# A change to a kernel

A Trainium2 kernel in raw Bass. Each change is traced through the code before it is run; then its result is given, and at the end why.

## The inputs

From the reference program:

~~~python
D_MODEL = 1024
BATCH = 1
SEQ = 512
DEPTH = 1
DEC_BATCH = 8
DEC_SEQ = 8
PAST_LEN = 1024
PAGE_SIZE = 128
HEAD_DIM = 64
MIX_WIDTH = D_MODEL
GROUP_WIDTH = MIX_WIDTH // 4
N_GROUP_HEADS = GROUP_WIDTH // HEAD_DIM
H_RWKV = N_GROUP_HEADS
H_FOX = N_GROUP_HEADS
H_MOBA = N_GROUP_HEADS
H_SB = N_GROUP_HEADS
H_ATT = H_FOX + H_MOBA + H_SB
RWKV_DECAY_RANK = 64
RWKV_A_RANK = 64
RWKV_GATE_RANK = 128
N_RWKV_COLS = 3 * GROUP_WIDTH + RWKV_DECAY_RANK + RWKV_A_RANK + RWKV_GATE_RANK
N_IN = N_RWKV_COLS + 3 * H_ATT * HEAD_DIM + H_FOX
D_FF = 4 * D_MODEL
MOBA_BLOCK = 256
MOBA_TOPK = 3
Q_BLOCK = 128
MOBA_Q_BLOCK = 64
RMS_EPS = 1e-6
RWKV_GN_EPS = 64e-5
RWKV_DECAY_OFFSET = 0.5
FORGET_BIAS = 3.0
POOL_NUM = 5
POOL_DEN = 4
kernel_name = 'hybrid_rwkv7_fox_moba_stickbreaking_step'
~~~

The reference program's inputs, by name, type and shape:

~~~text
x_prompt: float32 [1, 512, 1024]
x_sample: float32 [8, 8, 1024]
cache_kv: float32 [1, 80, 128, 2, 12, 64]
cache_logf: float32 [1, 80, 128, 4]
state_wkv: float32 [1, 8, 4, 64, 64]
state_shift: float32 [1, 8, 1024]
page_table: int32 [8, 8]
attn_norm: float32 [1, 1024]
w_in: float32 [1, 1024, 3332]
rwkv_mu: float32 [1, 1024]
rwkv_w0: float32 [1, 256]
rwkv_w_up: float32 [1, 64, 256]
rwkv_a0: float32 [1, 256]
rwkv_a_up: float32 [1, 64, 256]
rwkv_g_up: float32 [1, 128, 256]
rwkv_k_k: float32 [1, 256]
rwkv_k_a: float32 [1, 256]
rwkv_r_k: float32 [1, 4, 64]
rwkv_gn_w: float32 [1, 256]
rwkv_gn_b: float32 [1, 256]
q_norm: float32 [1, 8, 64]
k_norm: float32 [1, 8, 64]
b_forget: float32 [1, 4]
w_out: float32 [1, 1024, 1024]
mlp_norm: float32 [1, 1024]
w_mlp_up: float32 [1, 1024, 4096]
w_mlp_down: float32 [1, 4096, 1024]
~~~

## The kernel

This version passes the check below. Parts that the changes do not touch are left out, as marked.

~~~python
from contextlib import ExitStack
import numpy as np
import concourse.bass as bass
from concourse import mybir
F32 = mybir.dt.float32
I32 = mybir.dt.int32
F32R = mybir.dt.float32r
ALU = mybir.AluOpType
ACT = mybir.ActivationFunctionType
AX = mybir.AxisListType
D = 1024
SEQ, DB, DT = 512, 8, 8
NS = DB * DT
T = SEQ + NS
PAST, PAGE = 1024, 128
# ... lines 16 to 18 left out
AW = H_ATT * HD
N_RW = 1024
DFF = 4 * D
KT = D // 128
CH = 64
NCH = T // CH
TILES = [(i * 128, 128) for i in range(4)] + [(SEQ, NS)]
# ... lines 26 to 31 left out
KEYS = PAST + NS
# ... lines 33 to 42 left out
N_RC = 2112
S_MASK, S_HB, S_IOTA, S_QBD = 0, 256, 512, 516
N_SC = S_QBD
NG_B = 4
A_FROM = 23
N_W = 3 * 4096 + 64
# ... lines 49 to 59 left out
    rc = np.zeros((128, N_RC), np.float32)
    same = q[:, None] // DT == t[None, :] // DT
    for at, keep in ((R_SU, q[:, None] < t[None, :]), (R_IU, q[:, None] <= t[None, :])):
# ... lines 63 to 88 left out
def build(nc, d, o):
    ctx = ExitStack()
    with ctx:
        def sb(name, shape, dt=F32):
            return ctx.enter_context(nc.sbuf_tensor(name, shape, dt))
        def sem(name):
            return ctx.enter_context(nc.semaphore(name))
        cst = sb("cst", [128, N_CST])
        with ExitStack() as early:
            rcL, prm0, VQL = (early.enter_context(nc.sbuf_tensor(n, shape, dt)) for n, shape, dt in (
                ("rcL", [128, N_RC], F32R), ("prm0", [128, N_PRM], F32), ("VQL", [128, 7680], F32R)))
        rc = sb("rc", [128, N_RC])
        prm = sb("prm", [128, N_PRM])
        VQ = sb("VQ", [128, 7680])
# ... lines 103 to 108 left out
        with ExitStack() as before:
            W, HM, QK, AR = (before.enter_context(nc.sbuf_tensor(n, shape, F32)) for n, shape in (
# ... lines 111 to 115 left out
        WL = sb("WL", [128, 2, 2048], F32R)
        Wraw = sb("Wraw", [128, 2, 2048])
        WH = sb("WH", [128, 2, 2048], F32R)
        h2L = sb("h2L", [128, 8, T], F32R)
        h2H = sb("h2H", [128, 8, T], F32R)
# ... lines 121 to 128 stand in the diff
        mixT = HM
        qT, kT = QK[:, 0:6, :], QK[:, 6:12, :]
        ring = VQ[:, 5 * AW:].rearrange("p (g t c) -> p g t c", g=2, t=5)
        x2 = VQ[:, 0:5 * D].rearrange("p (t c) -> p t c", t=5)
# ... lines 133 to 141 left out
        ARf = AR[:, :, :].rearrange("p a c -> p (a c)")
# ... lines 143 to 197 left out
        NP_ = 3
# ... lines 199 to 217 left out
        Z = [[ARf[:, at2 + x * KEYS:at2 + (x + 1) * KEYS] for x in range(3)], [Zw[:, 0, :], Zw[:, 1, :], X4[:, 0:KEYS]]]
        T1 = ARf[:, at1:at1 + KEYS]
        at3 = at2 + 3 * KEYS
        KTr = [KTw[:, c, :] for c in range(3)] + [ARf[:, at3:at3 + 512]]
        PTr = [ARf[:, a:a + 3 * 128] for a in (at3 + 512, at1 + KEYS, at1 + KEYS + 3 * 128)]
        assert at1 + KEYS + 6 * 128 <= 7 * 2 * T and at3 + 512 + 3 * 128 <= 16 * 2 * T
# ... lines 224 to 231 stand in the diff
        in_resid = sem("in_resid")
# ... lines 233 to 236 left out
        in_lf = sem("in_lf")
# ... lines 238 to 244 stand in the diff
        a_step = sem("a_step")
# ... lines 246 to 324 left out
        ys_ready = sem("ys_ready")
# ... lines 326 to 348 stand in the diff
        o_early = sem("o_early")
# ... lines 350 to 360 left out
        in_raw = [sem(f"in_raw{i}") for i in range(2)]
# ... lines 362 to 364 left out
        w_up = d["w_mlp_up"][0].rearrange("(k p) c -> p k c", p=128)
        w_dn = d["w_mlp_down"][0].rearrange("(k p) c -> p k c", p=128)
        QC = 384
        QH = QC // 2
# ... lines 369 to 380 left out
        def part(whole, i, low):
            cols = P_COLS[i][1]
            at = (i % 2) * (N_W // 2 + 32) + (0 if low else 8 * cols)
# ... lines 384 to 390 left out
        def piece_wait(eng, i):
            eng.wait_ge(in_w[i % 2], 16 * (i // 2 if i % 2 == 0 else i // 2 + 1))
# ... lines 393 to 401 left out
        out_raw = [rc[:, 0:2048], W[:, 64 + 2048:64 + 4096], Wraw[:, 0, :], Wraw[:, 1, :]]
        WRAW = 64 + 4096
# ... lines 404 to 433 stand in the diff
            return ((5, 3), (2, 7), (4, 6), (1, 5), (0, 3))[p][g]
        def o_taken(p):
# ... lines 436 to 443 stand in the diff
        def orows(name, i, c0, c1):
            t0, nr = TILES[i]
            if i < 4:
                return o[name + "_prompt"][t0:t0 + nr, c0:c1]
            return o[name + "_sample"][:, c0:c1]
        def pair(n, width=2 * 288):
            return PS[:, n * 1024:(n + 1) * 1024].rearrange("p (a t) -> p a t", a=2)[:, :, 0:width // 2]
        def page_at(eng, n):
            return bass.ds(eng.value_load(pt_sb[0:1, n:n + 1], min_val=0, max_val=d["cache_kv"].shape[1] - 1), 1)
        def halves(ap):
            return ap.rearrange("p (a t) -> p a t", a=2)
# ... lines 455 to 461 left out
        BY_ACT = {"Vt": (14, 1.0), "KQt": (15, 1.0), "BEt": (17, 1.0), "KEt": (18, 1.0), "T1": (9, 1.0),
# ... lines 463 to 471 left out
        UNITS = [(qt, j) for qt in range(3) for j in range(H_ATT // 2)] + [(3, j) for j in (0, 4, 1, 5, 2, 3)]
# ... lines 473 to 512 left out
        def page_wait(eng, kind, s):
            at = page_slot(kind, s)
            same = [x for x in PAGES[:PAGES.index((kind, s)) + 1] if page_slot(*x) == at]
            eng.wait_ge(in_page[at], 64 * len(same))
        def load_pages(eng, kind, s):
            at = page_slot(kind, s)
# ... lines 519 to 531 left out
            for bb in range(NG_B):
                src = d["cache_kv"][0, homes[bb], :, int(kind == "V"), :, :]
                eng.dma_start(ring4[at][:, bb, :], src.rearrange("n t h c -> (n t) (h c)")).then_inc(in_page[at], 64 // NG_B)
        def load_forgets(eng, first, landed):
            for n in range(first, DB * NPG, 2):
                b, p = divmod(n, NPG)
                eng.dma_start(Call[4 * b:4 * b + 4, p * PAGE:(p + 1) * PAGE],
                              d["logf_t"][page_at(eng, n), :, :].rearrange("n h t -> (n h) t")).then_inc(landed, 16)
# ... lines 540 to 545 left out
        def _(sp):
# ... lines 547 to 551 left out
            def load_piece(i):
                if i >= 2:
                    sp.wait_ge(*piece_used(i - 2))
# ... lines 555 to 567 stand in the diff
            load_piece(1)
            sp.dma_start(rc[:, 0:RC_KEPT], d["rc"][:, 0:RC_KEPT]).then_inc(in_rc, 16)
# ... lines 570 to 574 left out
            sp.dma_start(knorm, d["k_norm"].rearrange("l h d -> l (h d)").to_broadcast([128, 512])).then_inc(in_kn, 16)
# ... lines 576 to 578 left out
            sp.dma_start(rc[:, RC_KEPT:], d["rc"][:, RC_KEPT:]).then_inc(in_rc, 16)
# ... lines 580 to 605 left out
            for t in OUT_TILES:
                sp.dma_start(x2[0:TILES[t][1], t, :], xrows(t)).then_inc(in_resid, 16)
            for q in range(2):
                load_mlp(q)
# ... lines 610 to 619 stand in the diff
            sp.wait_ge(shift_out, 16 * 2)
        @block.gpsimd
        def _(pool):
# ... lines 623 to 625 left out
            for g in (2, 3):
                pool.wait_ge(qk_normed, 5 * (g + 1))
                for i, (t0, nr) in enumerate(TILES):
                    c0 = (g - 2) * QC
                    pool.dma_start(orows("kv", i, c0, c0 + QC), ring[0:nr, g % 2, i, :]).then_inc((k_out, k_out1)[g - 2], 16)
# ... lines 631 to 634 left out
            for i, (t0, nr) in enumerate(TILES):
                pool.dma_start(orows("kv", i, AW, 2 * AW).rearrange("n (h c) -> n h c", h=2),
                               ring[0:nr, :, i, :]).then_inc(stored, 16)
            pool.wait_ge(logf_ready, 1)
            for i, (t0, nr) in enumerate(TILES):
                pool.dma_start(orows("logf", i, 0, 4), logf[0:nr, 4 * i:4 * i + 4]).then_inc(stored, 16)
            pool.wait_ge(rw_done, 1)
            pool.dma_start(o["wkv_prompt"], X4[:, 3648:3776]).then_inc(stored, 16)
            pool.dma_start(o["wkv_sample"], X4[:, 0:1024]).then_inc(stored, 16)
# ... lines 644 to 649 stand in the diff
            pe.wait_ge(in_cst, 16)
            def turn_row(i):
                t0, nr = TILES[i]
# ... lines 653 to 662 left out
            def mm3(out, lhs, rhs, start, stop, skip=False):
                (lH, lL), (rH, rL) = lhs, rhs
                mm(out, lH, rH, start=start, stop=False, skip_group_check=skip)
                mm(out, lH, rL, start=False, stop=False, skip_group_check=skip)
                return mm(out, lL, rH, start=False, stop=stop, skip_group_check=skip)
            def normed(k, t):
                return HR[:, k, t], hL[k // 6][:, k % 6, t]
            def tile(g, t):
# ... lines 671 to 676 left out
                bank = (n % 4) * 512
# ... lines 678 to 1048 left out
            def output(p, i):
# ... lines 1050 to 1058 left out
                wH, wL = four(out_hi[i]), four(out_lo[i])
                for k in range(4):
                    kt = 4 * (i % 2) + k
# ... lines 1062 to 1108 left out
            def turn_normed(p):
# ... lines 1110 to 1121 stand in the diff
            for p in range(1, 5):
# ... lines 1123 to 1128 left out
            def up_part(f, a):
                q = f // 2
# ... lines 1131 to 1137 stand in the diff
                    mm(out, wH[:, k, c], h2L[:, k, t], start=False, stop=False)
                pe.wait_ge(w_lo, q + 1)
                for k in range(KT):
                    last = mm(out, wL[:, k, c], h2H[:, k, t], start=False, stop=(k == KT - 1))
# ... lines 1142 to 1206 stand in the diff
            def link(ins):
                steps[0] += 1
                ins.then_inc(a_step, 1)
                act.wait_ge(a_step, steps[0])
# ... lines 1211 to 1213 left out
            def row_deviation(i):
                t0, nr = TILES[i]
                act.wait_ge(in_x[i], 16)
                f(xs[0:nr, i, :], xin[0:nr, i, :], ACT.Square, accum_out=ssq[0:nr, i:i + 1]).then_inc(squares, 1)
                act.wait_ge(squares, i + 1)
                f(rstd[0:nr, i:i + 1], ssq[0:nr, i:i + 1], ACT.Sqrt, scale=1.0 / D, bias=eps[0:nr]).then_inc(std_ready, 1)
# ... lines 1220 to 1249 left out
            def take(g, t):
# ... lines 1251 to 1257 left out
                bank = (n % 4) * 512
# ... lines 1259 to 1421 left out
            def place_result(g):
# ... lines 1423 to 1425 left out
                for k in range(2):
                    for hf in range(2):
                        rows = slice(64 * hf, 64 * hf + 64)
                        dst = mixT[rows, 2 + k:8:2, c0:c0 + NG_B * DT].rearrange("p x (b q) -> p x b q", b=NG_B)
# ... lines 1430 to 1443 left out
            for what, i in ORDER:
# ... lines 1445 to 1478 left out
                    take_result(i)
# ... lines 1480 to 1500 stand in the diff
            def split_h2(p):
                t0, nr = TILES[OUT_TILES[p]]
                act.wait_ge(h2_f, p + 1)
                f(h2H[:, :, t0:t0 + nr], h2f[:, p % 2, :, 0:nr], ACT.Copy).then_inc(h2_hi, 1)
# ... lines 1505 to 1511 left out
            split_h2(2)
# ... lines 1513 to 1536 stand in the diff
            def link(ins):
                steps[0] += 1
                ins.then_inc(v_step, 1)
                dve.wait_ge(v_step, steps[0])
# ... lines 1541 to 1543 left out
            MUL, ADD, SUB, MAX, MIN = ALU.mult, ALU.add, ALU.subtract, ALU.max, ALU.min
# ... lines 1545 to 2087 left out
            def out_low(i):
                dve.wait_ge(o_hi, i)
                dve.wait_ge(o_ps, OUTS.index((0, 1)) + 1)
                tt(out_lo[i], out_raw[i], out_hi[i].bitcast(F32), SUB).then_inc(o_lo, 1)
# ... lines 2092 to 2095 left out
            dve.wait_ge(in_resid, 16 * 5)
            def add_product(x, bank, nr):
                if nr == 128:
                    return tt(x, x, PS[:, bank * 512:(bank + 1) * 512], ADD)
                tt(x[:, 0:256], x[:, 0:256], PS[0:NS, bank * 512:bank * 512 + 256], ADD)
                return tt(x[:, 256:512], x[:, 256:512], PS[64:64 + NS, bank * 512:bank * 512 + 256], ADD)
            def take_output(n):
                p, g = OUTS[n]
# ... lines 2104 to 2115 stand in the diff
                i = OUT_TILES[p]
                t0, nr = TILES[i]
                dve.wait_ge(x2_std, p + 1)
                link(recip(rstd[:, i:i + 1], rstd[:, i:i + 1]))
# ... lines 2120 to 2126 stand in the diff
                for k in (0, 4):
                    ins = tt(h[:, k:k + 4, :], PS[:, h2_at(p, k):h2_at(p, k) + 512].rearrange("p (k t) -> p k t", k=4)[:, :, 0:nr],
                             prm[:, C_MN + k:C_MN + k + 4].unsqueeze(2).to_broadcast([128, 4, nr]), MUL)
                ins.then_inc(h2_f, 1)
            def h2_low(p):
# ... lines 2132 to 2138 stand in the diff
            split_lo(0)
            scale_rows(0)
            take_output(5)
            split_lo(1)
# ... lines 2143 to 2152 left out
            h2_low(3)
# ... lines 2154 to 2175 stand in the diff
# ... lines 2176 to 2178 left out
    cst, rc, sc, pcst = constants()
# ... lines 2180 to 2193 left out
    arrays.update(cst=cst, rc=rc, sc=sc, pcst=pcst, prm=prm)
# ... lines 2195 to 2212 left out
~~~

## The check

Each version is built for the chip and then run in the instruction-level simulator with its race detector on. The run must end, and the outputs must be finite and agree with the reference within bounds. A version can fail by a data race, a semaphore race, a deadlock, NaN or inf, wrong values, a read of memory that it has not written, or a refusal by the build. The simulator fills memory that was never written with NaN and refuses most reads of bytes that still belong to an earlier tile. The race detector takes semaphore waits and drains, with what follows from them, as order. Queue order serves between TensorE's matmuls and transposes, except in the row-tile case below; on another engine it does not order a compute instruction's write after an earlier compute instruction's read, whatever the distance. It also counts as data races, when nothing orders them, two engines on one PSUM bank and 32-partition quadrant, reads included; two matmuls from different row tiles of one tiling mode into one bank and quadrant; and two Pool instructions in which different Q7 cores both read or both write the same 16 partitions, the cores being counted from each operand's start partition. A wait on an engine's compute instruction covers its earlier compute instructions. Most reads of SBUF or PSUM bytes last written under another tensor's name are refused, padding included.

## Change 1, to the kernel above

~~~diff
--- before.py
+++ after.py
@@ -121,8 +121,12 @@
         with ExitStack() as early:
             usR = early.enter_context(nc.sbuf_tensor("usR", [128, 36 * NS], F32R))
         us = sb("us", [128, 36, NS])
-        uH = sb("uH", [128, 16, T], F32R)
-        uL = sb("uL", [128, 16, T], F32R)
+        with ExitStack() as early:
+            Vf = early.enter_context(nc.sbuf_tensor("Vf", [128, 32, 288], F32))
+        VF = sb("VF", [128, 32, 288], F32R)
+        with ExitStack() as early:
+            Tf = early.enter_context(nc.sbuf_tensor("Tf", [128, 8, 1152], F32))
+        TF = sb("TF", [128, 8, 1152], F32R)
         PS = ctx.enter_context(nc.psum_tensor("PS", [128, 8 * 512], F32))
         ident = cst[:, K_ID:K_ID + 128]
         ones_head = cst[:, K_ONE:K_ONE + 128]
@@ -224,8 +228,24 @@
         Ys = X4[:, 2048 - AW:2048]
         X6 = VQ[:, 5 * D:]
         h2f = X6[:, 0:2048].rearrange("p (r k t) -> p r k t", r=2, k=8)
-        relu = X6[:, 0:2 * T].rearrange("p (r t) -> p r t", r=2)
-        uf = X6[:, 2 * T:4 * T].rearrange("p (r t) -> p r t", r=2)
+        yT = VQ[:, 0:8 * T].rearrange("p (d t) -> p d t", d=8)
+        relu = VQ[:, 8 * T:10 * T].rearrange("p (r t) -> p r t", r=2)
+        crossed = VQ[:, 8 * T + 288:8 * T + 864].rearrange("p (r t) -> p r t", r=2)
+        x2b = ARf[:, 9216:9216 + 5 * D].rearrange("p (t c) -> p t c", t=5)
+        P1c, U2, U3 = (rc[:, n * 288:(n + 1) * 288] for n in range(3))
+        S21 = rc[:, 864:864 + 1024]
+        B11, B21, B22 = range(3)
+        def u_block(p, which, low):
+            n = 6 * p + 2 * which + low
+            if n < 8:
+                return usR[:, n * 288:(n + 1) * 288]
+            if n < 14:
+                return VQL[:, 10 * T + (n - 8) * 288:10 * T + (n - 7) * 288]
+            if n < 22:
+                return (h2H, h2L)[(n - 14) // 4][:, (n - 14) % 4, 288:T]
+            return (WH, WL)[n - 22][:, 1, 1536:1536 + 288]
+        def u_sums(whole, p, low):
+            return whole[:, 8 * p + 4 * low:8 * p + 4 * low + 4, :]
         in_const = sem("in_const")
         in_cst = sem("in_cst")
         in_prm = sem("in_prm")
@@ -238,7 +258,6 @@
         in_lfp = sem("in_lfp")
         in_lora = sem("in_lora")
         in_kn = sem("in_kn")
-        dn_used = sem("dn_used")
         y_stored = sem("y_stored")
         stored = sem("stored")
         v_step = sem("v_step")
@@ -326,23 +345,27 @@
         yt_ps = sem("yt_ps")
         yt_ev = sem("yt_ev")
         o_ps = sem("o_ps")
-        o_ev = sem("o_ev")
+        resid_ev = sem("resid_ev")
         x2_ssq = sem("x2_ssq")
         x2_std = sem("x2_std")
         x2s_ready = sem("x2s_ready")
-        h2_ps = sem("h2_ps")
-        h2_ready = sem("h2_ready")
+        turned = sem("turned")
+        v_split = sem("v_split")
         u_ps = sem("u_ps")
-        u_ev = sem("u_ev")
-        u_relu = sem("u_relu")
+        u_act = sem("u_act")
         u_hi = sem("u_hi")
-        u_lo = sem("u_lo")
+        u_dve = sem("u_dve")
         h2_f = sem("h2_f")
         h2_hi = sem("h2_hi")
         w_hi = sem("w_hi")
         w_lo = sem("w_lo")
-        y_ps = sem("y_ps")
-        y_ready = sem("y_ready")
+        s_sum = sem("s_sum")
+        s_hi = sem("s_hi")
+        s_lo = sem("s_lo")
+        g_ps = sem("g_ps")
+        x2_home = nc.dram_tensor("x2_home", [T, D], F32, kind="Internal").ap()
+        x_copied = sem("x_copied")
+        c_sum = sem("c_sum")
         in_wp = [sem(f"in_wp{i}") for i in range(3)]
         in_wo = [sem(f"in_wo{i}") for i in range(4)]
         in_up = [sem(f"in_up{i}") for i in range(2)]
@@ -404,30 +427,62 @@
         out_lo = [None, WL[:, 0, :]] + [WR[:, WRAW + i * 2048:WRAW + (i + 1) * 2048] for i in range(2)]
         out_hi = [None, WH[:, 1, :], usR[:, 0:2048], WH[:, 0, :]]
         OUT_TILES = (4, 2, 3, 0, 1)
-        mlp = []
-        for half in range(2):
-            mlp += [w_up[:, :, half * 2048 + g * 256:][:, :, 0:256] for g in range(8)]
-            mlp += [w_dn[:, half * 16 + g * 4:half * 16 + g * 4 + 4, n * 512:(n + 1) * 512]
-                    for n in range(2) for g in range(4)]
-        NM = len(mlp)
+        NR = 4
+        N_T = 4
+        NQ = 8 * NR - 4
+        NM = NQ + 4
+        def quad_kind(i):
+            r, x = divmod(i + 4, 8)
+            return ("up" if x < 4 else "down"), r, x % 4
+        def mlp_half(q, h):
+            kind, r, j = quad_kind(q - 4) if q >= 4 else ("up", 0, q)
+            if kind == "up":
+                return w_up[:, 4 * h:4 * h + 4, (4 * r + j) * 256:(4 * r + j + 1) * 256]
+            return w_dn[:, 8 * r + h:8 * r + 8:2, j * 256:(j + 1) * 256]
         FIRST_UP = [(14336, 16384), (4608, 6656)]
         def mlp_place(ring, q):
-            k = 8 if q % 16 < 8 else 4
             if q >= 2:
-                return ring[:, q % 2, :].rearrange("p (k c) -> p k c", k=k)
+                return ring[:, q % 2, :].rearrange("p (k c) -> p k c", k=8)
             at = FIRST_UP[q][int(ring is WH)]
             if ring is Wraw:
                 ap = ARf[:, at:at + 2048]
             else:
-                whole = (uH if at < 9216 else uL)[:, :, :].rearrange("p a t -> p (a t)")
+                whole = (VF if at < 9216 else TF)[:, :, :].rearrange("p a t -> p (a t)")
                 ap = whole[:, at % 9216:at % 9216 + 2048]
-            return ap.rearrange("p (k c) -> p k c", k=k)
-        def mlp_used(q):
-            half, g = divmod(q, 16)
-            if g < 8:
-                return u_ps, 16 * half + 2 * (g + 1)
-            n, g = divmod(g - 8, 4)
-            return (dn_used, 6 * half + 3 * n + g + 1) if g < 3 else (y_ps, 5 * (2 * half + n + 1))
+            return ap.rearrange("p (k c) -> p k c", k=8)
+        def pair_used(i, p):
+            return g_ps, 7 * i + (2, 4, 6, 7)[p]
+        def pair_free(i, p):
+            return pair_used(i - 1, p) if i else (u_ps, 6 + p // 2 * 2)
+        def relu_at(f):
+            return f + f // 2 + 1
+        def squared(n):
+            return 3 * n + 3 if n < 4 else 9 + n
+        def copied(i):
+            return sum(2 - (quad_kind(x)[0] == "down" and quad_kind(x)[1] > 0) for x in range(i))
+        def form(ring, n):
+            return ring[:, n // 4, (n % 4) * 512:(n % 4 + 1) * 512].rearrange("p (k c) -> p k c", k=4)
+        def form_pair(ring, p):
+            return ring[:, p // 2, (p % 2) * 1024:(p % 2 + 1) * 1024].rearrange("p (f k c) -> p f k c", f=2, k=4)
+        def raw_block(q, i, j):
+            return mlp_place(Wraw, q)[:, 4 * j:4 * j + 4, i * 128:(i + 1) * 128]
+        def raw_pair(i, p):
+            if p == 1:
+                return S21.rearrange("p (f k c) -> p f k c", f=2, k=4)
+            return mlp_place(Wraw, i + 4)[:, 2 * p:2 * p + 4, :].rearrange("p k (f c) -> p f k c", f=2)
+        def raw_landed(eng, q):
+            eng.wait_ge(in_raw[q % 2], 32 * (q // 2))
+        def quad_bank(i, n):
+            return 4 * (i % 2) + n
+        def bank288(i, n):
+            return PS[:, quad_bank(i, n) * 512:quad_bank(i, n) * 512 + 288]
+        def pair_no(i):
+            kind, r, j = quad_kind(i)
+            return 4 * r + j
+        def h2_block(whole, j, a):
+            return whole[:, 4 * j:4 * j + 4, a * 288:(a + 1) * 288]
+        def t_block(whole, n):
+            return whole[:, n, :].rearrange("p (k t) -> p k t", k=4)
         OUTS = [(1, 0), (2, 0), (0, 1), (0, 0), (3, 0), (1, 1), (2, 1), (3, 1), (4, 1), (4, 0)]
         MIX = (4, 5, 6, 7, 0, 1, 2, 3)
         def o_bank(p, g):
@@ -436,8 +491,6 @@
             return max(OUTS.index((p, g)) for g in range(2)) + 1
         def h2_at(p, k):
             return ((5, 3), (2, 7), (4, 6), (1, 5), (2, 4))[p][k // 4] * 512 + (k % 4) * 128
-        def y_bank(half, n, t):
-            return (5 * n + t) % 8
         def xrows(i):
             t0, nr = TILES[i]
             return d["x_prompt"][0, t0:t0 + nr, :] if i < 4 else d["x_sample"].rearrange("b t c -> (b t) c")
@@ -555,13 +608,14 @@
                 c0, cols = P_COLS[i]
                 sp.dma_start(piece_raw(i), w_in[:, :, c0:c0 + cols]).then_inc(in_w[i % 2], 16)
             def load_mlp(q):
-                if q >= 4:
+                if q >= 6:
+                    sp.wait_ge(s_lo, N_T + 4 * (q - 5))
+                elif q >= 4:
                     sp.wait_ge(w_hi, q - 1)
                     sp.wait_ge(w_lo, q - 1)
-                    if (q - 2) % 16 >= 8:
-                        sp.wait_ge(*mlp_used(q - 2))
                 landed = in_up[q] if q < 2 else in_raw[q % 2]
-                sp.dma_start(mlp_place(Wraw, q), mlp[q]).then_inc(landed, 16)
+                for h in range(2):
+                    sp.dma_start(mlp_place(Wraw, q)[:, 4 * h:4 * h + 4, :], mlp_half(q, h)).then_inc(landed, 16)
             for n in range(3):
                 cols = slice(n * 128, (n + 1) * 128)
                 sp.dma_start(piece_raw(0)[:, :, cols], w_in[:, :, cols]).then_inc(in_wp[n], 16)
@@ -610,10 +664,20 @@
             sp.wait_ge(o_ps, 10)
             for q in range(2, NM):
                 load_mlp(q)
-            for i, (t0, nr) in enumerate(TILES):
-                sp.wait_ge(y_ready, 16 + i)
-                sp.dma_start(orows("y", i, 0, D), x2[0:nr, i, :]).then_inc(y_stored, 16)
-            sp.wait_ge(y_stored, 16 * 5)
+                if q == 3:
+                    sp.wait_ge(resid_ev, 10)
+                    for i, (t0, nr) in enumerate(TILES):
+                        sp.dma_start(x2_home[t0:t0 + nr, :], x2[0:nr, i, :]).then_inc(y_stored, 16)
+                elif q == NM - 2:
+                    sp.wait_ge(y_stored, 16 * 5)
+                    sp.wait_ge(g_ps, 7 * (NQ - 4))
+                    for i, (t0, nr) in enumerate(TILES):
+                        sp.dma_start(x2b[0:nr, i, :], x2_home[t0:t0 + nr, :]).then_inc(in_resid, 16)
+            for n, i in enumerate((4, 0, 1, 2, 3)):
+                t0, nr = TILES[i]
+                sp.wait_ge(resid_ev, 15 + n)
+                sp.dma_start(orows("y", i, 0, D), x2b[0:nr, i, :]).then_inc(y_stored, 16)
+            sp.wait_ge(y_stored, 16 * 10)
             sp.wait_ge(stored, 16 * (5 + 5 + 2))
             sp.wait_ge(k_out, 16 * 5)
             sp.wait_ge(k_out1, 16 * 5)
@@ -644,6 +708,23 @@
             pool.wait_ge(zn_ps, 2)
             pool.wait_ge(zn_ev, 2)
             pool.dma_start(four(out_raw[0]), w_out_piece(0)).then_inc(in_wo[0], 16)
+            tt = nc.gpsimd.tensor_tensor
+            ADD, SUB = ALU.add, ALU.subtract
+            s1, s2 = S21[:, 512:1024].rearrange("p (k c) -> p k c", k=4), S21[:, 0:512].rearrange("p (k c) -> p k c", k=4)
+            for i in range(NQ):
+                q = i + 4
+                if i:
+                    pool.wait_ge(s_lo, N_T + 4 * i)
+                else:
+                    pool.wait_ge(s_sum, N_T)
+                raw_landed(pool, q)
+                tt(s1, raw_block(q, 1, 0), raw_block(q, 1, 1), ADD).then_inc(s_sum, 1)
+                pool.wait_ge(s_sum, N_T + 4 * i + 1)
+                tt(raw_block(q, 1, 0), raw_block(q, 0, 0), raw_block(q, 1, 0), SUB).then_inc(s_sum, 1)
+                tt(s2, s1, raw_block(q, 0, 0), SUB).then_inc(s_sum, 1)
+                pool.wait_ge(s_sum, N_T + 4 * i + 3)
+                pool.wait_ge(s_lo, N_T + 4 * i + 3)
+                tt(raw_block(q, 0, 1), raw_block(q, 0, 1), s2, SUB).then_inc(s_sum, 1)
         @block.tensor
         def _(pe):
             mm, turn = nc.tensor.matmul, nc.tensor.transpose
@@ -1110,12 +1191,12 @@
                 i = OUT_TILES[p]
                 t0, nr = TILES[i]
                 pe.wait_ge(x2s_ready, p + 1)
-                pe.wait_ge(o_ev, o_taken(p))
+                pe.wait_ge(resid_ev, o_taken(p))
                 if p == 4:
                     pe.wait_ge(h2_f, 3)
                 for k in range(KT):
                     last = turn(PS[:, h2_at(p, k):h2_at(p, k) + nr], xs[0:nr, i, k * 128:(k + 1) * 128], ident[0:nr, 0:nr])
-                last.then_inc(h2_ps, 1)
+                last.then_inc(turned, 1)
             sample_output(1, range(KT))
             sample_output(0, range(2, KT))
             output(3, 1)
@@ -1131,7 +1212,7 @@
                 wH, wL = mlp_place(WH, q), mlp_place(WL, q)
                 c = slice((f % 2) * 128, (f % 2 + 1) * 128)
                 t = slice(a * 288, (a + 1) * 288)
-                out = pair(f)[:, a, :]
+                out = pair(f % 4)[:, a, :]
                 pe.wait_ge(w_hi, q + 1)
                 for k in range(KT):
                     mm(out, wH[:, k, c], h2H[:, k, t], start=(k == 0), stop=False)
@@ -1142,65 +1223,107 @@
                 return last
             for f in range(4):
                 if f == 0:
-                    pe.wait_ge(h2_ready, 3)
+                    pe.wait_ge(v_split, 3)
                     pe.wait_ge(h2_f, 4)
                 elif f == 1:
-                    pe.wait_ge(o_ev, 10)
+                    pe.wait_ge(resid_ev, 10)
                 up_part(f, 1)
                 if f == 1:
                     turn_normed(4)
-            pe.wait_ge(h2_ready, 5)
+            pe.wait_ge(v_split, 5)
             for f in range(4):
                 up_part(f, 0).then_inc(u_ps, 1)
-            for half in range(2):
-                for f in range(0 if half else 4, 16):
-                    q = 16 * half + f // 2
-                    if f % 2 == 0:
-                        pe.wait_ge(w_hi, q + 1)
-                        pe.wait_ge(w_lo, q + 1)
-                    if f >= 4:
-                        pe.wait_ge(u_relu, 16 * half + f - 3)
-                    elif half:
-                        pe.wait_ge(y_ready, 4 + 2 * f)
-                    out = pair((f + half) % 4)
-                    wH, wL = mlp_place(WH, q), mlp_place(WL, q)
-                    c = slice((f % 2) * 128, (f % 2 + 1) * 128)
-                    for k in range(KT):
-                        for a in range(2):
-                            t = slice(a * 288, (a + 1) * 288)
-                            last = mm3(out[:, a, :], (wH[:, k, c], wL[:, k, c]), (h2H[:, k, t], h2L[:, k, t]),
-                                       k == 0, k == KT - 1)
-                    last.then_inc(u_ps, 1)
-                for n in range(2):
-                    for g in range(4):
-                        q = 16 * half + 8 + 4 * n + g
-                        pe.wait_ge(w_hi, q + 1)
-                        pe.wait_ge(w_lo, q + 1)
-                        if n == 0:
-                            if g == 0:
-                                pe.wait_ge(u_relu, 16 * half + 16)
-                            pe.wait_ge(u_hi, 16 * half + 4 * g + 4)
-                            pe.wait_ge(u_lo, 16 * half + 4 * g + 4)
-                        wH, wL = mlp_place(WH, q), mlp_place(WL, q)
-                        for t, (t0, nr) in enumerate(TILES):
-                            if n == 1 and g == 0 and t >= 3:
-                                pe.wait_ge(y_ready, 10 * half + t - 2)
-                            bank = y_bank(half, n, t)
-                            for k in range(4):
-                                kt = 4 * g + k
-                                if t < 4:
-                                    last = mm3(PS[0:nr, bank * 512:(bank + 1) * 512],
-                                               (uH[:, kt, t0:t0 + nr], uL[:, kt, t0:t0 + nr]), (wH[:, k, :], wL[:, k, :]),
-                                               kt == 0, kt == 15)
-                                    continue
-                                for h, rows in enumerate((slice(0, NS), slice(64, 64 + NS))):
-                                    last = mm(PS[rows, bank * 512:bank * 512 + 256], us[:, kt, :],
-                                              mlp_place(Wraw, q)[:, k, h * 256:(h + 1) * 256], start=(kt == 0),
-                                              stop=(kt == 15), skip_group_check=True)
-                            if g == 3:
-                                last.then_inc(y_ps, 1)
-                            elif t == 4:
-                                last.then_inc(dn_used, 1)
+            for a in (1, 0):
+                for f in range(4, 8):
+                    if a:
+                        pe.wait_ge(u_act, relu_at(f - 4))
+                    last = up_part(f, a)
+                    if a == 0:
+                        last.then_inc(u_ps, 1)
+            def quad(i):
+                kind, r, j = quad_kind(i)
+                def product(n, moving, bank, start, ks=range(4)):
+                    wH, wL = form(WH, n), form(WL, n)
+                    out = bank288(i, bank)
+                    for k in ks:
+                        last = mm3(out, (wH[:, k, :], wL[:, k, :]), moving(k), start and k == 0, k == 3, skip=not start or len(ks) < 4)
+                    if 3 in ks:
+                        last.then_inc(g_ps, 1)
+                def plain(jj, a):
+                    if kind == "up":
+                        return lambda k: (h2_block(h2H, jj, a)[:, k, :], h2_block(h2L, jj, a)[:, k, :])
+                    which = {(0, 0): B11, (1, 0): B21, (1, 1): B22}[jj, a]
+                    return lambda k: (u_block(k, which, 0), u_block(k, which, 1))
+                def mixed(n):
+                    if kind == "up":
+                        return lambda k: (t_block(TF, n - 1)[:, k, :], t_block(TF, n + 3)[:, k, :])
+                    return lambda k: (VF[:, 8 * k + n - 1, :], VF[:, 8 * k + 4 + n - 1, :])
+                def forms(p):
+                    pe.wait_ge(s_hi, N_T + 4 * i + p + 1)
+                    pe.wait_ge(s_lo, N_T + 4 * i + p + 1)
+                forms(0)
+                if i < 2:
+                    pe.wait_ge(u_act, relu_at(5 + 2 * i))
+                else:
+                    pe.wait_ge(c_sum, 4 * (i - 1))
+                    pe.wait_ge(x_copied, copied(i - 1))
+                if i == 4:
+                    pe.wait_ge(s_lo, N_T)
+                first = ((0, plain(0, 0), 0), (1, mixed(3), 3), (2, mixed(2), 1), (3, mixed(1), 2))
+                if kind == "down" and j == 0:
+                    pe.wait_ge(u_dve, 3 * (4 * r + 3))
+                    pe.wait_ge(v_split, 5 + 4 * r + 3)
+                    for n, moving, bank in first:
+                        if n == 2:
+                            forms(1)
+                        product(n, moving, bank, True, range(3))
+                    pe.wait_ge(u_dve, 3 * (4 * r + 3) + 2)
+                    for n, moving, bank in first:
+                        if n == 1:
+                            pe.wait_ge(v_split, 5 + 4 * r + 4)
+                        product(n, moving, bank, False, (3,))
+                    pe.wait_ge(u_dve, 3 * (4 * r + 4))
+                else:
+                    for n, moving, bank in first:
+                        if n == 2:
+                            forms(1)
+                        product(n, moving, bank, True)
+                forms(2)
+                pe.wait_ge(x_copied, copied(i) + 1)
+                if i == NQ - 1:
+                    pe.wait_ge(c_sum, 4 * i)
+                    turn_out(0, range(6))
+                    turn_out(1, range(6))
+                product(4, plain(1, 0), 0, False)
+                pe.wait_ge(c_sum, 4 * i + 2)
+                product(5, mixed(4), 3, False)
+                if i == NQ - 1:
+                    turn_out(2, range(6))
+                    turn_out(3, range(6))
+                forms(3)
+                pe.wait_ge(c_sum, 4 * i + 3)
+                product(6, plain(1, 1), 2, False)
+            def y_at(t, k):
+                if t == 4 or k < 6:
+                    return (t % 2 * 2 if t < 4 else 0) * 512 + k * 128
+                return (2 + t // 2) * 512 + t % 2 * 256 + (k - 6) * 128
+            def turn_out(t, ks):
+                t0, nr = TILES[t]
+                if t in (2, 3) and 0 in ks:
+                    pe.wait_ge(resid_ev, 10 + t - 1)
+                elif t == 4:
+                    pe.wait_ge(resid_ev, 13)
+                elif 6 in ks:
+                    pe.wait_ge(resid_ev, 14)
+                for k in ks:
+                    last = turn(PS[0:nr, y_at(t, k):y_at(t, k) + 128], yT[:, k, t0:t0 + nr], ident)
+                last.then_inc(turned, 1)
+            for i in range(NQ):
+                quad(i)
+            pe.wait_ge(c_sum, 4 * NQ)
+            turn_out(4, range(8))
+            for t in range(4):
+                turn_out(t, range(6, 8))
         @block.scalar
         def _(act):
             steps = [0]
@@ -1480,21 +1603,17 @@
                 elif what == "T":
                     place_result(i)
             def split_hi(q):
-                if q >= NM:
-                    return
-                if q >= 4:
-                    act.wait_ge(*mlp_used(q - 2))
                 if q < 2:
-                    act.wait_ge(in_up[q], 16)
+                    act.wait_ge(in_up[q], 32)
                 else:
-                    act.wait_ge(in_raw[q % 2], 16 * (q // 2))
+                    raw_landed(act, q)
                 f(mlp_place(WH, q), mlp_place(Wraw, q), ACT.Copy).then_inc(w_hi, 1)
             split_out(2)
             split_out(3)
             def square_rows(p):
                 i = OUT_TILES[p]
                 t0, nr = TILES[i]
-                act.wait_ge(o_ev, o_taken(p))
+                act.wait_ge(resid_ev, o_taken(p))
                 f(xs[0:nr, i, :], x2[0:nr, i, :], ACT.Square, accum_out=ssq[0:nr, i:i + 1]).then_inc(x2_ssq, 1)
                 act.wait_ge(x2_ssq, p + 1)
                 f(rstd[:, i:i + 1], ssq[:, i:i + 1], ACT.Sqrt, scale=1.0 / D, bias=eps).then_inc(x2_std, 1)
@@ -1513,24 +1632,102 @@
             split_h2(3)
             square_rows(4)
             split_h2(4)
-            for half in range(2):
-                for n in range(16):
-                    m = 16 * half + n
-                    act.wait_ge(u_ps, m + 1)
-                    r, u = relu[:, m % 2, :], uf[:, m % 2, :]
-                    if half and n == 0:
-                        act.wait_ge(y_ps, 10)
-                    f(halves(r), pair((n + half) % 4), ACT.Relu).then_inc(u_relu, 1)
-                    act.wait_ge(u_relu, m + 1)
-                    if m >= 2:
-                        act.wait_ge(u_lo, m - 1)
-                    f(u, r, ACT.Square).then_inc(u_ev, 1)
-                    f(us[:, n, :], r[:, SEQ:T], ACT.Square)
-                    f(uH[:, n, :], r, ACT.Square).then_inc(u_hi, 1)
-                    if n % 2:
-                        split_hi(16 * half + n // 2 + 2)
-                for g in range(8):
-                    split_hi(16 * half + g + 10)
+            def form_hi(i, p):
+                act.wait_ge(*pair_free(i, p))
+                if p == 2:
+                    raw_landed(act, i + 4)
+                else:
+                    act.wait_ge(s_sum, N_T + 4 * i + (2, 3, 0, 4)[p])
+                if p == 3:
+                    ins = f(form(WH, 6), raw_block(i + 4, 0, 1), ACT.Copy)
+                else:
+                    ins = f(form_pair(WH, p), raw_pair(i, p), ACT.Copy)
+                ins.then_inc(s_hi, 1)
+            def high(n, which):
+                src = (relu[:, 0, 0:288], relu[:, 1, 0:288], relu[:, 1, 288:T])[which]
+                f(u_block(n % 4, which, 0), src, ACT.Copy).then_inc(u_hi, 1)
+            def high_sums(n):
+                act.wait_ge(u_dve, 3 * n + 1)
+                f(u_sums(VF, n % 4, 0), u_sums(Vf, n % 4, 1), ACT.Copy).then_inc(u_hi, 1)
+            def copy_p1(i):
+                act.wait_ge(g_ps, 7 * i + 1)
+                if i:
+                    act.wait_ge(c_sum, 4 * (i - 1) + 1)
+                f(P1c, bank288(i, 0), ACT.Copy).then_inc(x_copied, 1)
+            def last_quarter(i):
+                c22 = relu[:, 1, 288:T]
+                act.wait_ge(c_sum, 4 * i + 3)
+                link(f(c22, c22, ACT.Relu))
+                link(f(c22, c22, ACT.Square))
+                high(pair_no(i), B22)
+            def first_quarter(i):
+                kind, r, j = quad_kind(i)
+                act.wait_ge(g_ps, 7 * i + 5)
+                if kind == "down":
+                    f(yT[:, 2 * j, 0:288], bank288(i, 0), ACT.Copy).then_inc(x_copied, 1)
+                    return
+                c11 = relu[:, 0, 0:288]
+                act.wait_ge(u_dve, 3 * pair_no(i))
+                f(c11, bank288(i, 0), ACT.Relu).then_inc(x_copied, 1)
+                act.wait_ge(x_copied, copied(i + 1))
+                link(f(c11, c11, ACT.Square))
+                high(pair_no(i), B11)
+            def crossed_quarters(i):
+                act.wait_ge(c_sum, 4 * i + 4)
+                link(f(crossed, crossed, ACT.Relu))
+                f(crossed, crossed, ACT.Square).then_inc(u_act, 1)
+                act.wait_ge(u_act, squared(pair_no(i)))
+                high(pair_no(i), B21)
+            act.wait_ge(y_stored, 16 * 5)
+            for n in range(8):
+                p = n // 2
+                act.wait_ge(u_ps, n + 1)
+                if p and n % 2 == 0:
+                    act.wait_ge(u_dve, 3 * p)
+                r = relu[:, n % 2, :]
+                f(halves(r), pair(n % 4), ACT.Relu).then_inc(u_act, 1)
+                act.wait_ge(u_act, relu_at(n))
+                if n % 2 == 0:
+                    link(f(r, r, ACT.Square))
+                    if p == 2:
+                        act.wait_ge(s_sum, 1)
+                    high(p, B11)
+                else:
+                    f(r, r, ACT.Square).then_inc(u_act, 1)
+                    act.wait_ge(u_act, squared(p))
+                    high(p, B22)
+                    high(p, B21)
+                    if n < 4:
+                        split_hi(p + 2)
+                    if n == 5:
+                        form_hi(0, 0)
+                        form_hi(0, 1)
+                    high_sums(p)
+                if n == 3:
+                    for x in range(4):
+                        act.wait_ge(s_sum, x + 1)
+                        f(t_block(TF, x), t_block(Tf, (6, 5, 6, 7)[x]), ACT.Copy).then_inc(s_hi, 1)
+            form_hi(0, 2)
+            for i in range(NQ):
+                kind, r, j = quad_kind(i)
+                was_up = i > 0 and quad_kind(i - 1)[0] == "up"
+                if was_up:
+                    crossed_quarters(i - 1)
+                copy_p1(i)
+                if was_up and kind == "down":
+                    high_sums(pair_no(i - 1))
+                form_hi(i, 3)
+                if was_up and kind == "up":
+                    high_sums(pair_no(i - 1))
+                if i < NQ - 1:
+                    form_hi(i + 1, 0)
+                    form_hi(i + 1, 1)
+                if kind == "up":
+                    last_quarter(i)
+                if kind == "up" or r == 0:
+                    first_quarter(i)
+                if i < NQ - 1:
+                    form_hi(i + 1, 2)
         @block.vector
         def _(dve):
             steps = [0]
@@ -2104,12 +2301,8 @@
                 t = OUT_TILES[p]
                 t0, nr = TILES[t]
                 dve.wait_ge(o_ps, n + 1)
-                add_product(x2[0:nr, t, g * 512:(g + 1) * 512], o_bank(p, g), nr).then_inc(o_ev, 1)
+                add_product(x2[0:nr, t, g * 512:(g + 1) * 512], o_bank(p, g), nr).then_inc(resid_ev, 1)
             def split_lo(q):
-                if q >= NM:
-                    return
-                if q >= 4:
-                    dve.wait_ge(*mlp_used(q - 2))
                 dve.wait_ge(w_hi, q + 1)
                 tt(mlp_place(WL, q), mlp_place(Wraw, q), mlp_place(WH, q).bitcast(F32), SUB).then_inc(w_lo, 1)
             def scale_rows(p):
@@ -2120,7 +2313,7 @@
                 ts(xs[0:nr, i, :], x2[0:nr, i, :], rstd[0:nr, i:i + 1], None, MUL).then_inc(x2s_ready, 1)
             def take_h2(p):
                 t0, nr = TILES[OUT_TILES[p]]
-                dve.wait_ge(h2_ps, p + 1)
+                dve.wait_ge(turned, p + 1)
                 h = h2f[:, p % 2, :, 0:nr]
                 if p >= 2:
                     dve.wait_ge(h2_hi, p - 1)
@@ -2132,7 +2325,7 @@
                 t0, nr = TILES[OUT_TILES[p]]
                 h = h2f[:, p % 2, :, 0:nr]
                 dve.wait_ge(h2_hi, p + 1)
-                tt(h2L[:, :, t0:t0 + nr], h, h2H[:, :, t0:t0 + nr].bitcast(F32), SUB).then_inc(h2_ready, 1)
+                tt(h2L[:, :, t0:t0 + nr], h, h2H[:, :, t0:t0 + nr].bitcast(F32), SUB).then_inc(v_split, 1)
             for n in range(4):
                 take_output(n)
             take_output(4)
@@ -2154,22 +2347,153 @@
             scale_rows(4)
             take_h2(4)
             h2_low(4)
-            for half in range(2):
-                for n in range(16):
-                    m = 16 * half + n
-                    dve.wait_ge(u_hi, m + 1)
-                    tt(uL[:, n, :], uf[:, m % 2, :], uH[:, n, :].bitcast(F32), SUB).then_inc(u_lo, 1)
-                    if n % 2:
-                        split_lo(16 * half + n // 2 + 2)
-                for n in range(2):
-                    for g in range(3):
-                        split_lo(16 * half + 10 + 4 * n + g)
-                    for t, (t0, nr) in enumerate(TILES):
-                        dve.wait_ge(y_ps, 10 * half + 5 * n + t + 1)
-                        x = x2[0:nr, t, n * 512:(n + 1) * 512]
-                        bank = y_bank(half, n, t)
-                        add_product(x, bank, nr).then_inc(y_ready, 1)
-                    split_lo(16 * half + 13 + 4 * n)
+            def h2_raw(n, j, a):
+                return tt(t_block(Tf, n), h2_block(h2H, j, a).bitcast(F32), h2_block(h2L, j, a).bitcast(F32), ADD)
+            def t_diff(n, x, y):
+                return tt(t_block(Tf, n), t_block(Tf, x), t_block(Tf, y), SUB)
+            def t_low(n, x):
+                dve.wait_ge(s_hi, n)
+                tt(t_block(TF, n + 3), t_block(Tf, x), t_block(TF, n - 1).bitcast(F32), SUB).then_inc(s_lo, 1)
+            def turn_forms(n):
+                if n == 1:
+                    link(h2_raw(3, 0, 1))
+                    link(h2_raw(7, 0, 0))
+                    t_diff(6, 3, 7).then_inc(s_sum, 1)
+                    dve.wait_ge(s_sum, 1)
+                    t_low(1, 6)
+                elif n == 2:
+                    link(h2_raw(7, 1, 1))
+                    t_diff(5, 7, 6).then_inc(s_sum, 1)
+                    dve.wait_ge(s_sum, 2)
+                elif n == 3:
+                    t_diff(6, 7, 3).then_inc(s_sum, 1)
+                    dve.wait_ge(s_sum, 3)
+                    link(h2_raw(3, 1, 0))
+                    t_low(3, 6)
+                else:
+                    t_diff(7, 3, 5).then_inc(s_sum, 1)
+                    dve.wait_ge(s_sum, 4)
+                    t_low(2, 5)
+                    t_low(4, 7)
+            def form_lo(i, p):
+                dve.wait_ge(s_hi, N_T + 4 * i + p + 1)
+                if p == 3:
+                    ins = tt(form(WL, 6), raw_block(i + 4, 0, 1), form(WH, 6).bitcast(F32), SUB)
+                else:
+                    ins = tt(form_pair(WL, p), raw_pair(i, p), form_pair(WH, p).bitcast(F32), SUB)
+                ins.then_inc(s_lo, 1)
+            def sum_u(n):
+                r0a, r0b, r1a, r1b = (relu[:, r, c:c + 288] for r in range(2) for c in (0, 288))
+                t1, t2, t3, t4 = (Vf[:, 8 * (n % 4) + 4 + x, :] for x in range(4))
+                dve.wait_ge(u_act, squared(n))
+                link(tt(t1, r0b, r0a, SUB))
+                link(tt(t2, r1b, t1, SUB))
+                link(tt(t3, r1b, r0b, SUB))
+                tt(t4, r1a, t2, SUB).then_inc(u_dve, 1)
+            def low(n, which):
+                src = (relu[:, 0, 0:288], relu[:, 1, 0:288], relu[:, 1, 288:T])[which]
+                return tt(u_block(n % 4, which, 1), src, u_block(n % 4, which, 0).bitcast(F32), SUB)
+            def low_ends(n):
+                dve.wait_ge(u_hi, 4 * n + 2)
+                link(low(n, B11))
+                low(n, B22).then_inc(u_dve, 1)
+            def low_crossed(n):
+                dve.wait_ge(u_hi, 4 * n + 3)
+                low(n, B21).then_inc(u_dve, 1)
+            def low_sums(n):
+                dve.wait_ge(u_hi, 4 * n + 4)
+                p = n % 4
+                tt(u_sums(VF, p, 1), u_sums(Vf, p, 1), u_sums(VF, p, 0).bitcast(F32), SUB).then_inc(v_split, 1)
+            def partial_sums(i):
+                kind, r, j = quad_kind(i)
+                dve.wait_ge(x_copied, copied(i) + 1)
+                dve.wait_ge(g_ps, 7 * i + 3)
+                if i:
+                    dve.wait_ge(c_sum, 4 * i)
+                tt(U2, bank288(i, 1), P1c, ADD).then_inc(c_sum, 1)
+                dve.wait_ge(c_sum, 4 * i + 1)
+                tt(U3, bank288(i, 3), U2, ADD).then_inc(c_sum, 1)
+                dve.wait_ge(c_sum, 4 * i + 2)
+                dst = relu[:, 1, 288:T] if kind == "up" else yT[:, 2 * j + 1, 288:T]
+                if kind == "up":
+                    dve.wait_ge(u_hi, 4 * pair_no(i))
+                elif r:
+                    link(tt(dst, dst, U3, ADD))
+                dve.wait_ge(g_ps, 7 * i + 4)
+                tt(dst, bank288(i, 2), U3 if kind == "up" or not r else dst, ADD).then_inc(c_sum, 1)
+                if kind == "down" and r:
+                    both = yT[:, 2 * j:2 * j + 2, :].rearrange("p d t -> p (d t)")[:, 288:864].rearrange("p (r t) -> p r t", r=2)
+                    link(tt(both, both, U2.unsqueeze(1).to_broadcast([128, 2, 288]), ADD))
+            def first_sum(i):
+                kind, r, j = quad_kind(i)
+                y = yT[:, 2 * j, 0:288]
+                dve.wait_ge(g_ps, 7 * i + 5)
+                link(tt(y, y, bank288(i, 0), ADD))
+            def crossed_sums(i):
+                kind, r, j = quad_kind(i)
+                dve.wait_ge(g_ps, 7 * i + 7)
+                b = quad_bank(i, 2)
+                src = PS[:, b * 512:(b + 2) * 512].rearrange("p (r t) -> p r t", r=2)[:, :, 0:288]
+                dst, more = crossed, U2.unsqueeze(1).to_broadcast([128, 2, 288])
+                if kind == "down":
+                    dst = yT[:, 2 * j:2 * j + 2, :].rearrange("p d t -> p (d t)")[:, 288:864].rearrange("p (r t) -> p r t", r=2)
+                    if r:
+                        more = dst
+                tt(dst, src, more, ADD).then_inc(c_sum, 1)
+            def take_out(n, t, ks):
+                t0, nr = TILES[t]
+                if n == 0:
+                    dve.wait_ge(in_resid, 16 * 10)
+                dve.wait_ge(turned, 5 + n + 1)
+                x = x2b[0:nr, t, ks[0] * 128:(ks[-1] + 1) * 128]
+                at = (t % 2 * 2 if t < 4 else 0) * 512 if ks[0] == 0 else (2 + t // 2) * 512 + t % 2 * 256
+                tt(x, x, PS[0:nr, at:at + len(ks) * 128], ADD).then_inc(resid_ev, 1)
+            for p in range(4):
+                sum_u(p)
+                low_ends(p)
+                low_crossed(p)
+                if p < 2:
+                    split_lo(p + 2)
+                if p == 2:
+                    form_lo(0, 0)
+                    form_lo(0, 1)
+                low_sums(p)
+                if p == 1:
+                    for n in range(1, 5):
+                        turn_forms(n)
+            form_lo(0, 2)
+            for i in range(NQ):
+                kind, r, j = quad_kind(i)
+                if i:
+                    crossed_sums(i - 1)
+                was_up = i > 0 and quad_kind(i - 1)[0] == "up"
+                if i > 1 and quad_kind(i - 2)[0] == "up" and was_up:
+                    low_sums(pair_no(i - 2))
+                if was_up and kind == "down":
+                    sum_u(pair_no(i - 1))
+                    low_ends(pair_no(i - 1))
+                    low_sums(pair_no(i - 1))
+                    low_crossed(pair_no(i - 1))
+                form_lo(i, 3)
+                if was_up and kind == "up":
+                    sum_u(pair_no(i - 1))
+                    low_ends(pair_no(i - 1))
+                    low_crossed(pair_no(i - 1))
+                partial_sums(i)
+                if i == NQ - 1:
+                    take_out(0, 0, range(6))
+                    take_out(1, 1, range(6))
+                if kind == "down" and r:
+                    first_sum(i)
+                if i < NQ - 1:
+                    for p in range(3):
+                        form_lo(i + 1, p)
+            take_out(2, 2, range(6))
+            take_out(3, 3, range(6))
+            crossed_sums(NQ - 1)
+            take_out(4, 4, range(8))
+            for t in range(4):
+                take_out(5 + t, t, range(6, 8))
 def _channels(a, n):
     return np.ascontiguousarray(np.asarray(a).reshape(n, 128).T)
 def kernel(**inputs):
~~~

### Trace

1. The hunks, in order.
 - Allocation: `uH`, `uL` go; `Vf`/`VF` and `Tf`/`TF` come, each pair on one address.
 - Views: `yT`, `relu`, `crossed` in `VQ`; `x2b` in `ARf`; `P1c`, `U2`, `U3`, `S21` in `rc`; `u_block` over `usR`, `VQL`, `h2H`, `h2L`, `WH`, `WL`.
 - Semaphores: `o_ev`, `h2_ps`, `y_ps` and others go; `resid_ev`, `turned`, `v_split`, `u_act`, `u_dve`, `s_sum`, `s_hi`, `s_lo`, `g_ps`, `x_copied`, `c_sum` come, with a DRAM tensor `x2_home`.
 - Helpers: `quad_kind`, `mlp_half`, `form`, `form_pair`, `raw_block`, `raw_pair`, bank helpers.
 - SP: two half loads per piece, x2 parked in `x2_home` and fetched back.
 - Pool: four weight sums per quad.
 - PE: `quad(i)` of seven products, then output turns.
 - ACT and DVE: high parts, low parts, sums, final adds.

2. Space. `uH` took 16*576*4 = 36864 bytes per partition; `VF` takes 32*288*4 = 36864 and `TF` 8*1152*4 = 36864. The totals do not move. `FIRST_UP` puts q=0 at `TF` 5120..9215 and q=1 at `VF` 4608..8703, both inside 9216.

3. `u_block` ranges. n runs 0..23. n<8 ends at 8*288 = 2304 = 36*64 in `usR`. n=13 ends in `VQL` at 5760+6*288 = 7488, below 7680. n=14..21 use k 0..3, columns 288:576 of `h2H`/`h2L`. n=22, 23 use 1536:1824 of slot 1, past form 6, which ends at 1536. Can the h2 blocks still be wanted? The up quads read `plain` (0,0), (1,0), (1,1), never (0,1). `up_part` with a=1 for f=4..7 precedes the a=0 parts that raise `u_ps` to 5, and `act.wait_ge(s_sum, 1)` follows the DVE read in `h2_raw(3, 0, 1)`. The blocks are free.

4. x2 under `relu`. `relu` is `VQ` 4608..5759 and x2 reaches 5119. SP waits `resid_ev` 10, stores five tiles onto `y_stored`, and ACT waits `y_stored` 80 before its first relu. The h2f part below 5760 was last read for `h2_low(4)`, which gives `v_split` 5; PE waits 5 before raising `u_ps`. Ordered.

5. `turn_forms`. Tf rows 5..7 lie on q=0's old weights; DVE reaches them after `squared(1)` = 6, whose ACT side waited `u_ps` 4, so PE is past q=0. Row 6 is rewritten in step n=3 after `s_sum` 2 (waited) and after `t_low(1, 6)` waited `s_hi` 1, by which time ACT had read the old row 6. Row 3 becomes high part x=3 only after `s_sum` 4. Raw bytes are read as `Tf` and split bytes as `TF`, so the names agree. `s_lo` stands at 4 afterwards, which is `N_T`.

6. Loads. Each piece now raises its semaphore by 32: q=2 gives `in_raw[0]` 32 and q=4 gives 64, which is `32 * (q // 2)`. For q=6 SP waits `s_lo` 4+4 = 8, the end of quad 0, whose raw was q=4 in the same slot. For q=31 it waits 4+104 = 108, quad 25, raw 29. Could a wait be met by the wrong load? The next load of a slot is issued only after all forms of the previous one, so the count is unambiguous. `mlp_half` fills `[:, 4h:4h+4, :]` for h = 0, 1: eight k of 256 columns, 2048 elements.

7. Pool sums, quad 0 (q=4). `s1` raises `s_sum` to 5; the second operation overwrites `raw_block(q, 1, 0)` after waiting for 5; `s2` follows with 7. The last waits 7 and `s_lo` 7, then writes `raw_block(q, 0, 1)` and gives 8. All operands are SBUF and all 128 partitions, legal for GpSimd. ACT's pair 0 waits 4+2 = 6, pair 1 waits 7, form 6 waits 8. The counts agree. `rc` was last used by the output projection, which PE finished before `u_ps`.

8. The forms themselves. `form(ring, n)` takes 512 columns as k=4, c=128. `form_pair(ring, p)` takes `(p % 2) * 1024` to the next 1024 as `"p (f k c) -> p f k c", f=2, k=4`, so shape [128, 2, 4, 128], 1024 elements per partition. What does ACT copy into it? For p=1, `S21` is 1024 columns split with f=2, k=4: [128, 2, 4, 128], matching. For p=0 and p=2 the source is `mlp_place(Wraw, i + 4)[:, 2 * p:2 * p + 2, :].rearrange("p k (f c) -> p f k c", f=2)`.

9. The size of that source. `mlp_place` with q=4 gives [128, 8, 256]. With p=0 the slice is k 0:2, [128, 2, 256]; the rearrange makes [128, 2, 2, 128], 512 elements. With p=2 the slice is k 4:6, again 512. Is a different k meant, such as two k of 512 columns? No: `mlp_place` always ends in `k=8` on 2048 columns, and `raw_block` reads `4 * j:4 * j + 4` of 128 columns from the same view, so one form has four k. Products 0, 1, 4 and 5 run k over `range(4)` of `form(WH, n)`, so the destination size is the used one. Nothing reconciles 2 with 4.

10. Who runs it. `form_hi(0, 0)` at ACT's n=5 issues `f(form_pair(WH, 0), raw_pair(0, 0), ACT.Copy)`: output 1024 elements per partition, input 512, with no broadcast dimension of size 1. `form_lo(0, 0)` issues a tensor_tensor with output and second input [128, 2, 4, 128] and first input [128, 2, 2, 128]. An element-by-element operation cannot pair these. The Trainium skill's page on DVE scalar operands and write accounting says the number of elements written must equal what the destination pattern promises, else the engine hangs; so no sound meaning exists on the chip either. The instruction is constructed while the kernel is built, before any simulation.

11. Remaining places, briefly. The eight quad banks alternate `4 * (i % 2) + n`, and from i=2 the PE waits `c_sum` 4(i-1) and `copied(i - 1)` before reusing them. `copied(4)` = 8 for four down quads of r=0. `x2b` occupies ARf 9216..14335 and its loads raise `in_resid` from 80 to 160, which `take_out` waits for.

12. Weighing. The synchronisation examined holds with real counts. The mismatch of steps 8 to 10 is met on every build, at quad 0, and precedes any run. The forecast is that the builder refuses the copy of a [128, 2, 2, 128] operand into [128, 2, 4, 128]. Should it be let through, half of each weight pair would have no source and the values would be wrong.

Verdict before the run: the build refuses it (chance of passing: 4 in 100).

### Result

The version failed with a data race.

~~~text
PsumBankConflict: PSUM bank conflict (core 0): DVE READ(PS) and the earlier PE WRITE(PS) both use PSUM bank 2, partitions 0-31, and nothing orders them: the earlier instruction is PE instruction #6880 and engine DVE is only synchronized with PE instructions through #6878.
Prior Instruction I-11352 :  PE Matmult out=[dt.float32@PS_set+1408:[[4096, 128], [1, 128]]] in=[dt.float32@cst_set:[[580, 128], [1, 128]], dt.float32@VQ_set+4160:[[7680, 128], [1, 128]]] start_tensor_calc=True stop_tensor_calc=True is_transpose=True tile_size=(128, 128) tile_position=(0, 0)  update:S[turned]++1
Current Instruction I-15330 : DVE TensorTensor wait:S[turned]>=11 out=[dt.float32@AR_set+9984:[[18432, 128], [1, 256]]] in=[dt.float32@AR_set+9984:[[18432, 128], [1, 256]], dt.float32@PS_set+1024:[[4096, 128], [1, 256]]] op=AluOpType.add  update:S[resid_ev]++1
~~~

## Trying a fix

DVE's wait for `turned` 11 lets it read PS 1024..1279, columns 768..1023 of tile 0. The earlier PE write at 1408 is `y_at(1, 7)`: 1024 + 256 + 128. Both lie in bank 2, because `y_at` puts the last two blocks of tiles 0 and 1 there, and of tiles 2 and 3 in bank 3. `turned` is 5 after the normed rows and 10 after `turn_out(4, range(8))`; tile 0 gives 11, tile 1 gives 12. The added `dve.wait_ge(turned, 5 + n + 1)` covers only the tile itself. `take_out(7, 2, ...)` repeats the slip, 13 against 14. Each first reader must wait for its bank's second writer; extending DVE's wait needs no bank move. The refusal forecast misread `raw_pair`, whose slice ends at `2 * p + 4`.

~~~diff
--- before.py
+++ after.py
@@ -2445,5 +2445,5 @@
                 if n == 0:
                     dve.wait_ge(in_resid, 16 * 10)
-                dve.wait_ge(turned, 5 + n + 1)
+                dve.wait_ge(turned, 5 + n + 1 + int(n in (5, 7)))
                 x = x2b[0:nr, t, ks[0] * 128:(ks[-1] + 1) * 128]
                 at = (t % 2 * 2 if t < 4 else 0) * 512 if ks[0] == 0 else (2 + t // 2) * 512 + t % 2 * 256
~~~

The waits become 12, 12, 14, 14 for the four short takes, so both writers of bank 2 or 3 finish before DVE reads it. PE's last turns need only `resid_ev` 14, given by `take_out(3, ...)`, so no cycle arises, and `turned` does reach 14. Earlier takes use banks that PE re-enters only after `resid_ev` 11 to 14. The fault lies near the kernel's end; remaining risk is another late race or wrong values in the seven-product sums. Chance of passing: 85 in 100.

The patched version passed the check.

The run bears out the added order: no race is reported, though the patched version was not run on a chip. The patch cures the fault. It gives up the overlap of the short takes of tiles 0 and 2 with the last turns of tiles 1 and 3. The forecast's "need only `resid_ev` 14" is false: `pe.wait_ge(c_sum, 4 * NQ)` and `resid_ev` 13 come first in PE's order. DVE raises both before its wait for 12, so no cycle follows.

## Why change 1 failed

The check judges accesses of two engines to PSUM by bank and quadrant, not by address. The Trainium skill's PSUM page agrees and measures TensorE writes against VectorE reads on disjoint columns of one bank: `PSUM_COLLISION` and wrong data. On the chip the two accesses would raise that error when they overlap in time. Before the change `y_bank` gave neighbouring tiles different banks, with one `y_ps` count per tile.

The trace in hindsight. Steps 8 and 9 misread the code. The printed line is `mlp_place(Wraw, i + 4)[:, 2 * p:2 * p + 4, :]`, whereas step 8 quoted `+ 2` and step 9 counted with it. With four rows of 256 the rearrange gives [128, 2, 4, 128], 1024 elements, equal to `form_pair`; p = 2 takes rows 4 to 7. Steps 10 and 12 fall with it: no refusal and no missing half. The patched version keeps that line and passes.

Step 11 took the quad banks but no step entered `y_at`, `turn_out` or the bank reads of the last `take_out` calls, though step 1 listed the output turns. Of `take_out` it checked only the wait on `in_resid`. Putting t = 0 and t = 1 into `y_at` and comparing the results by bank would have shown the shared one.

To carry over. When PSUM results are packed into part of a bank, list bank and quadrant for each producer turn. Check that the next TensorE write there waits for the other engine's read of its neighbour, or that the read waits for that write, even at disjoint columns. The same holds for any two engines on one bank and quadrant, two readers included. Recopy a slice from the diff before resting a shape mismatch on it.
